# A change to a kernel

A Trainium2 kernel in raw Bass. Each change is traced through the code before it is run; then its result is given, and at the end why.

## The inputs

From the reference program:

~~~python
D_MODEL = 1024
BATCH = 1
SEQ = 512
DEPTH = 2
HEAD_DIM = 64
NSA_HEADS = 8
NSA_KV_HEADS = 2
NSA_GROUP = NSA_HEADS // NSA_KV_HEADS
SB_HEADS = 8
CMP_BLOCK = 32
CMP_STRIDE = 16
SLC_BLOCK = 64
SLC_TOPK = 16
WINDOW = 512
WIN_QBLOCK = 128
SLC_QCHUNK = 64
SB_QBLOCK = 128
D_FF = 2816
CONV_WIDTH = 3
ROPE_THETA = 10000.0
RMS_EPS = 1e-6
NEG_INF = -1e30
FORCE_BONUS = 1e4
NSA_WIDTH = NSA_HEADS * HEAD_DIM
KV_WIDTH = NSA_KV_HEADS * HEAD_DIM
SB_WIDTH = SB_HEADS * HEAD_DIM
IN_SPLITS = (NSA_WIDTH, 6 * KV_WIDTH, 3 * NSA_HEADS, 3 * SB_WIDTH, 2 * D_MODEL)
IN_WIDTH = sum(IN_SPLITS)
DEPTH_2 = 1
NA_HEADS = 8
NA_WIDTH = NA_HEADS * HEAD_DIM
NA_ROWS = 8
NA_COLS = 16
GRID_W = 64
DIL_PAIRS = ((128, 1), (512, 4), (2048, 16))
NB_GROUPS = len(DIL_PAIRS)
NB_HEADS_PER_GROUP = 4
NB_HEADS = NB_GROUPS * NB_HEADS_PER_GROUP
NB_WIDTH = NB_HEADS * HEAD_DIM
ALIBI_MAX_EXP = 8.0
LOCAL_QBLOCK = 64
N_IN = 3 * NA_WIDTH + 3 * NB_WIDTH + 2 * D_MODEL
NORM_EPS = 1e-6
def setup_inputs(seed=0):
    out = dict(first_inputs(seed))
    for name, value in second_inputs(seed + 1).items():
        if name != "x":
            out[name + "_2"] = value
    return out
def setup_inputs(seed=0):
    import zlib
    import numpy as np
    out = dict(_drawn_inputs(seed))
    spreads = {}
    factors = {'ck_pe': 28.492,
     'ck_b1': 48.519,
     'cv_pe': 4.859,
     'cv_b1': 7.888,
     'conv_b': 4.051,
     'g_post_ffn': 3.237,
     'ffn1_pre_g_2': 3.345,
     'ffn1_post_g_2': 4.931,
     'na_rpb_2': 2.773,
     'mix_post_g_2': 2.782,
     'ffn2_pre_g_2': 3.945,
     'ffn2_post_g_2': 5.8}
    for name, (base, spread) in spreads.items():
        noise = np.random.default_rng([zlib.crc32(name.encode()), seed]).standard_normal(out[name].shape)
        drawn = base * np.exp(spread * noise) if base else spread * noise
        out[name] = jnp.asarray(drawn.astype(out[name].dtype))
    for name, factor in factors.items():
        out[name] = (out[name] * factor).astype(out[name].dtype)
    return out
~~~

## The kernel

This version passes the check below. Parts that the changes do not touch are left out, as marked.

~~~python
import concourse.bass as bass
from concourse import mybir
from contextlib import ExitStack
import numpy as np
P = 128
T = 512
D = 1024
KT = D // P
TT = T // P
HD = 64
FF = 2816
FT = FF // P
FH = FT // 2
DEPTH = 2
NCMP = 31
# ... lines 16 to 32 left out
CONST_COLS, CONST_N = _columns((("ident", P), ("invfreq", 1), ("sinsign", 1), ("unused", 30), ("negtri", P), ("causal", P), ("strictneg", P),
                                ("cmpadd", TT * NCMP), ("cmpmul", TT * NCMP), ("unused_end", 8)))
CONST_FIRST = P + 2
CONST2_COLS, CONST2_N = _columns((("dist0", 3 * P), ("dist1", P), ("dist2", P), ("namask", 3 * 32), ("sel", 2 * P), ("unused", 32)))
ORDER = (1, 4, 4)
BAND = 48
TOEP = 16 * BAND
WIN = 2 * P
NA_KIND, NA_COL, NA_V = (0, 1, 1, 2), (0, 8, 24, 32), ((0, 1), (4, 5), (5, 6), (2, 3))
V_COL = (0, 16, 32, 48, 8, 24, 40)
BAND_KEY, BAND_V = (0, 64, 192, 256), ((0, 1), (4, 5), (5, 6), (2, 3))
CH = D // 512
# ... lines 45 to 50 stand in the diff
TURN_PARTS = (6.28125, 0.0019340515136718750, 2 * np.pi - 6.28125 - 0.0019340515136718750)
ROUND = 1.5 * 2.0 ** 23
PI_IN = 3.1415925
def shape_constants():
    c, c2 = np.zeros((P, CONST_N), np.float32), np.zeros((P, CONST2_N), np.float32)
    def put(name, a):
        to, (at, n) = (c, CONST_COLS[name]) if name in CONST_COLS else (c2, CONST2_COLS[name])
        to[:a.shape[0], at:at + n] = a
    r = np.arange(P)
    put("ident", np.eye(P))
# ... lines 61 to 86 left out
def build(nc, A, consts, consts2, toep, out):
# ... lines 88 to 92 left out
    with ctx:
        def sem(name):
            return ctx.enter_context(nc.semaphore(name))
        def keep(name, shape, dt=f32):
            return ctx.enter_context(nc.sbuf_tensor(name, shape, dt))
# ... lines 98 to 112 left out
        raw = keep("raw", [P, 2, 2048])
# ... lines 114 to 116 left out
        acc = keep("acc", [P, T])
# ... lines 118 to 123 left out
        ident = C("ident")
        class Region:
# ... lines 126 to 129 left out
            def get(self, name, shape, dt=f32):
                return self.stack.enter_context(nc.sbuf_tensor(name, shape, dt))
            def __exit__(self, *a):
                self.stack.__exit__(*a)
        hh = keep("hh", [P, KT, T], f32r)
        with Region() as r:
            gp_d = r.get("gp_d", [P, D])
        hl = keep("hl", [P, KT, T], f32r)
        with Region() as r:
# ... lines 139 to 160 left out
            with Region() as q:
                onhi = q.get("onhi", [P, 4, T], f32r)
                onlo = q.get("onlo", [P, 4, T], f32r)
                with Region() as n:
                    nqT = n.get("nqT", [P, 4, T])
                    kT = n.get("kT", [P, 4, T])
                    nv = n.get("nv", [P, TT, 4 * HD])
# ... lines 168 to 170 left out
                    gate = n.get("gate", [P, TT, 24])
# ... lines 172 to 193 left out
                with Region() as n:
                    yhi = n.get("yhi", [P, KT, T], f32r)
                    ylo = n.get("ylo", [P, KT, T], f32r)
# ... lines 197 to 201 left out
        with Region() as r:
# ... lines 203 to 211 left out
            with Region() as q:
# ... lines 213 to 253 left out
                with Region() as n:
                    y2hi = n.get("y2hi", [P, KT, T], f32r)
                    y2lo = n.get("y2lo", [P, KT, T], f32r)
# ... lines 257 to 261 left out
        pair = [ctx.enter_context(nc.psum_tensor(f"pair{i}", [P, 2, 512], f32)) for i in range(4)]
        bank = [pair[i // 2][:, i % 2, :] for i in range(8)]
        YSUM = bank[6]
        x_in = [sem(f"x_in{i}") for i in range(TT)]
        w_loaded = [sem("w_loaded0"), sem("w_loaded1")]
        hi_ready = sem("hi_ready")
        lo_ready = sem("lo_ready")
        tile_done = sem("tile_done")
        dve_read = sem("dve_read")
        SEMS = {}
# ... lines 272 to 278 stand in the diff
            gates_set y_set y2_hi y_ready
            aff_done conv_done gelu_done act_mul act_hi_done act_ready
            aqk_act aqk_dve av_turned av_act av_dve tab_in namask_set na_scores na_biased na_exp na_scaled na_transposed na_copied na_pv na_ohi na_ofree
            bqk_act bqk_dve dtab_set dil_scores dil_biased dil_exp dil_scaled dil_transposed dil_copied dil_pv ob_copied ln_done lse_ready lseT_done lseT_ready mx_ready aexp_done
            alpha_ready alpha_b alpha_used ob_hi ob_ready out_st""".split():
            SEMS[name] = sem(name)
        S = type("Named", (), SEMS)
        NSA = [step for t in range(4) for step in [(t, None, None)] + [(t, b, i) for b in range(2) for i in range(TT)]]
        NSA_SCORES = [k for k, step in enumerate(NSA) if step[1] is not None]
        NSA_AT = {k: a for a, k in enumerate(NSA_SCORES)}
# ... lines 289 to 307 left out
        def _(sp):
            def unit(v, s, parts):
                sp.wait_ge(lo_ready, 2 * v + s + 1)
                for dst, src in parts:
                    sp.dma_start(dst, src).then_inc(w_loaded[s], 16)
            def wide(W, c0, s):
                src = W.rearrange("(k p) c -> p k c", p=P)[:, :, bass.ds(c0, 256)]
                dst = raw[:, s, :].rearrange("p (k c) -> p k c", k=8)
                return [(dst[:, 0:4], src[:, 0:4]), (dst[:, 4:8], src[:, 4:8])]
            def twin(Wa, ca, Wb, cb, s):
# ... lines 318 to 323 stand in the diff
                src = W[k0 * P:k1 * P, c * 512:(c + 1) * 512].rearrange("(k p) c -> p k c", p=P)
                dst = raw[:, s, 0:n * 512].rearrange("p (k c) -> p k c", k=n)
                return [(dst[:, 0:2], src[:, 0:2]), (dst[:, 2:n], src[:, 2:n])]
            def row(g):
                return g.rearrange("(o d) -> o d", o=1).broadcast_to([P, D])
            def out_proj(v, s0, W):
                for j in range(4):
                    vv, s = at_unit(v, s0, j)
                    unit(vv, s, rows(W, j // 2, OUT_PARTS[j % 2], s))
            def down(v, s0, W, gp, gq_to=None, gq=None):
                n = len(DOWN_PARTS)
                for j in range(2 * n):
                    vv, s = at_unit(v, s0, j)
                    unit(vv, s, rows(W, j // n, DOWN_PARTS[j % n], s))
                    if j == 2:
                        sp.wait_ge(tile_done, 4 * v + 2 * s0)
                        sp.dma_start(gp_d[:, :], row(gp)).then_inc(S.gp_in, 16)
                if gq is not None:
                    sp.wait_ge(tile_done, 4 * v + 2 * s0 + 2 * (n + 2))
                    sp.dma_start(gq_to[:, :], row(gq)).then_inc(S.gq_in, 16)
            def gated(W, c0, Wp, kp, m, s):
                dst = raw[:, s, 0:(KT + kp) * P].rearrange("p (k c) -> p k c", k=KT + kp)
                return [(dst[:, 0:KT], W.rearrange("(k p) c -> p k c", p=P)[:, :, bass.ds(c0, P)]),
                        (dst[:, KT:KT + kp], Wp.rearrange("(k p) c -> p k c", p=P)[:, :, bass.ds(m * P, P)])]
            sp.dma_start(cst[:, 0:CONST_FIRST], consts[:, 0:CONST_FIRST]).then_inc(S.const_in, 16)
            unit(0, 0, wide(w_in[0], 0, 0))
            for i in range(TT):
                sp.dma_start(x[:, i, :], A["x"][0, i * P:(i + 1) * P, :]).then_inc(x_in[i], 16)
            for l in range(DEPTH):
                for c, name, k in ((2 * l, "conv_w", 0), (2 * l, "conv_w", 1), (2 * l + 1, "conv_w", 2), (2 * l + 1, "conv_b", None)):
                    src = A[name][l] if k is None else A[name][l, k]
                    r0 = 0 if (k == 0 or k == 2) else 44
                    sp.dma_start(crows[r0:r0 + 44, c, :], src.rearrange("(k p) -> k p", p=P)).then_inc(S.table_in, 16)
            sp.dma_start(cst[:, CONST_FIRST:], consts[:, CONST_FIRST:]).then_inc(S.const_rest, 16)
            for l in range(DEPTH):
                v0 = l * VL
                W = w_in[l]
                if l > 0:
                    unit(v0, 0, wide(W, 0, 0))
# ... lines 363 to 378 stand in the diff
                with sp.Fori(0, KT) as m:
                    unit(v0 + 6 + m, 0, gated(W, 2840 + P * m, A["w_proj_nsa"][l], 4, m, 0))
                    unit(v0 + 6 + m, 1, gated(W, 2840 + D + P * m, A["w_proj_sb"][l], 4, m, 1))
                out_proj(v0 + 14, 0, A["w_out"][l])
                sp.wait_ge(S.so_lo, 4 * l + 4)
                sp.dma_start(gp_o[:, :], row(A["g_post_mix"][l])).then_inc(S.gp_in, 16)
                sp.dma_start(gq_o[:, :], row(A["g_pre_ffn"][l])).then_inc(S.gq_in, 16)
                with sp.Fori(0, FH) as i:
                    for s in range(2):
                        unit(v0 + 16 + i, s, twin(A["w_up"][l], (2 * i + s) * P, A["w_up"][l], (2 * i + s) * P + FF, s))
# ... lines 389 to 391 left out
            def na_tables(r):
                for h in range(8):
                    src = bass.AP(tensor=toep.tensor, offset=(15 * h + 7 - r) * TOEP, ap=[[BAND, 16], [TOEP, 8], [1, BAND]])
                    sp.dma_start(tab[16 * r:16 * r + 16, h], src).then_inc(S.tab_in, 16)
            with sp.Fori(0, FH) as i:
                for s in range(2):
                    unit(v2 + i, s, twin(A["ffn1_w_gate_2"][0], (2 * i + s) * P, A["ffn1_w_up_2"][0], (2 * i + s) * P, s))
            down(v2 + 11, 0, A["ffn1_w_down_2"][0], A["ffn1_post_g_2"][0], gq_f, A["mix_pre_g_2"][0])
            W = w_in2[0]
            for u, (v, s) in enumerate(DIL_UNITS):
                unit(v, s, wide(W, 1536 + 768 * (u % 3) + 256 * (u // 3), s))
                if u == 1:
                    sp.wait_ge(tile_done, 2 * (DEPTH * UL + 34))
# ... lines 405 to 408 left out
            for u, (v, s) in enumerate(NA_UNITS):
                unit(v, s, wide(W, (0, 1024, 512)[u // 2] + 256 * (u % 2), s))
            with sp.Fori(0, KT) as m:
                unit(v2 + 24 + m, 1, gated(W, (m + 30) * P, A["w_branch_a_2"][0], 4, m, 1))
                unit(v2 + 25 + m, 0, gated(W, (m + 38) * P, A["w_branch_b_2"][0], 6, m, 0))
            out_proj(v2 + 32, 1, A["w_out_2"][0])
            sp.wait_ge(tile_done, 2 * (DEPTH * UL + 65))
            sp.dma_start(gp_2[:, :], row(A["mix_post_g_2"][0])).then_inc(S.gp_in, 16)
            sp.dma_start(gq_2[:, :], row(A["ffn2_pre_g_2"][0])).then_inc(S.gq_in, 16)
            with sp.Fori(0, FH) as i:
                for s in range(2):
                    unit(v2 + 34 + i + (1 + s) // 2, (1 + s) % 2, twin(A["ffn2_w_gate_2"][0], (2 * i + s) * P, A["ffn2_w_up_2"][0], (2 * i + s) * P, (1 + s) % 2))
# ... lines 421 to 426 left out
        def _(pool):
            pool.memset(warm[:, 0:1], 0.0).then_inc(lo_ready, 2)
            def rest(v, s):
                pool.wait_ge(hi_ready, 2 * v + s + 1)
                pool.tensor_tensor(wlo[:, s, :], raw[:, s, :], whi[:, s, :].bitcast(f32), ALU.subtract).then_inc(lo_ready, 1)
# ... lines 432 to 454 left out
            for m, home in enumerate(homes, 1):
# ... lines 456 to 458 left out
        def _(act):
            def upper(v, s, first=False):
                act.wait_ge(w_loaded[s], 32 * (v + 1))
                if not first:
                    act.wait_ge(tile_done, 4 * v + 2 * s - 2)
                act.activation(whi[:, s, :], raw[:, s, :], ACT.Copy).then_inc(hi_ready, 1)
            def tile(v, s, mt):
                act.wait_ge(tile_done, 4 * v + 2 * s + mt + 1)
# ... lines 467 to 469 left out
            def token_done(v, s, b, c, i):
                if i < TT - 1:
                    act.wait_ge(S.tok_done, 6 * b + 3 * c + i + 1)
                else:
                    act.wait_ge(tile_done, 4 * v + 2 * s + 2)
# ... lines 475 to 494 left out
            def pre_upper(m, i, s0):
                for h in range(2):
                    act.wait_ge(S.turned, 8 * m + 2 * i + h + 1)
                    act.activation(hh[:, 4 * h:4 * h + 4, i * P:(i + 1) * P],
                                   bank[4 * h + held(s0, i)][:, :].rearrange("p (k c) -> p k c", k=4), ACT.Copy).then_inc(S.hh_ready, 1)
# ... lines 500 to 528 left out
            def merge(v, s, yb, gab, yn):
                act.wait_ge(S.y_set, yn + 1)
                for b, (vv, ss) in enumerate(((v, s), (v + s, 1 - s))):
                    tile(vv, ss, 0)
                    act.activation(gab[b][:, :], bank[2 * ss][:, :], ACT.Sigmoid).then_inc(S.gates_set, 1)
                    upper(vv + 1, ss)
                act.wait_ge(S.y_set, yn + 2)
                act.activation(yb, YSUM[:, :], ACT.Copy).then_inc(S.y2_hi, 1)
            act.dma_start(posi[:, :], A["positions"].broadcast_to([P, T])).then_inc(S.pos_in, 16)
            act.dma_start(gq_s[:, :], A["g_pre_mix"][0].rearrange("(o d) -> o d", o=1).broadcast_to([P, D])).then_inc(S.gq_in, 16)
            for l in range(DEPTH):
                for kv, name in enumerate(("ck", "cv")):
# ... lines 541 to 556 left out
            act.activation(peT[:, :, :], bank[4][:, 0:4 * CMPL].rearrange("p (a c) -> p a c", a=4), ACT.Copy)
            act.activation(convc[:, :], bank[5][:, 0:CONVN], ACT.Copy).then_inc(S.tables_copied, 1)
# ... lines 559 to 562 left out
            act.dma_start(bass.AP(tensor=toep.tensor, offset=0, ap=[[TOEP, 120], [TOEP // 2, 2], [1, TOEP // 2]]),
                          acc[0:120, 0:TOEP // 2].rearrange("p (o c) -> p o c", o=1).broadcast_to([120, 2, TOEP // 2])).then_inc(S.toep_zero, 16)
            with act.Fori(0, DEPTH) as l:
# ... lines 566 to 568 left out
                def turned(v, s, mt, scale):
                    r = len(rope)
                    tile(v, s, mt)
                    if r >= 2:
                        act.wait_ge(S.rope_done, 7 * l + r - 1)
                    for qd in range(4):
                        to = 32 * (qd ^ 1)
                        o = act.activation(rs[to:to + 32, r % 2], bank[2 * s + mt][32 * qd:32 * qd + 32, :], ACT.Copy, scale=scale)
                    o.then_inc(S.rs_ready, 1)
                    rope.append(r)
                for i in range(2):
                    for mt in range(2):
                        turned(v0, i, mt, QSCALE)
                        if mt == 0:
                            upper(v0 + 1, i)
                turned(v0 + 1, 0, 0, 1.0)
                upper(v0 + 2, 0)
# ... lines 586 to 598 stand in the diff
                        o = act.activation(kT[(1 - g) * HD:(2 - g) * HD, 2 + b], kT[g * HD:(g + 1) * HD, b], ACT.Copy)
                o.then_inc(S.k_exchanged, 1)
                def sb_qk(c, s):
                    tile(v0 + 3 + c, s, 0)
# ... lines 603 to 610 stand in the diff
                o.then_inc(S.cmp_act, 1)
                sb_qk(0, 1)
                act.wait_ge(S.cmp_out, l + 1)
                act.activation(kcT[:, 0], bank[4][:, 0:NCMP], ACT.Copy)
                for g in range(2):
                    act.activation(kcT[(1 - g) * HD:(2 - g) * HD, 1], bank[4][g * HD:(g + 1) * HD, 0:NCMP], ACT.Copy)
                act.activation(vc[:, :, :], bank[4][0:NCMP, 64:192].rearrange("p (a c) -> p a c", a=2), ACT.Copy).then_inc(S.cmp_ready, 1)
                sb_qk(1, 0)
                act.wait_ge(S.cs_masked, l + 1)
                act.activation(cs[:, :, :], cs[:, :, :], ACT.Exp).then_inc(S.cs_exp, 1)
                sb_qk(1, 1)
                def sb_v(s):
                    tile(v0 + 5, s, 0)
                    act.activation(sv[:, 0:2, s * 256:(s + 1) * 256], bank[7][:, :].rearrange("p (i c) -> p i c", i=2), ACT.Copy).then_inc(S.sqk_act, 1)
                def nsa_exp(a):
# ... lines 626 to 630 left out
                    for hf in range(2):
                        o = act.activation(nP[:, a % 3, hf, 0:w], pair[a % 2][:, hf, 0:w], ACT.Exp,
                                           bias=nstat[:, 0, 2 * a + hf:2 * a + hf + 1], accum_out=nstat[:, 1, 2 * a + hf:2 * a + hf + 1])
                    o.then_inc(S.nsa_exp, 1)
                def nsa_copy(k):
# ... lines 636 to 639 left out
                    act.activation(nPT[:, k % 2, :, 0:w], pair[2][:, :, 0:w], ACT.Copy).then_inc(S.nsa_copied, 1)
                def nsa_upper(t):
                    act.wait_ge(S.nsa_pv, NK * l + 9 * t + 9)
                    act.activation(onhi[:, t], bank[6][:, :], ACT.Copy).then_inc(S.nsa_ohi, 1)
# ... lines 644 to 657 left out
                def sb_softplus(n):
# ... lines 659 to 663 left out
                    act.activation(e, pair[n % 3][:, :, 0:w], ACT.Abs)
# ... lines 665 to 668 left out
                def sb_upper(t):
                    act.wait_ge(S.spv_done, SBN * l + TT * t + TT)
                    act.activation(oshi[:, t], bank[6 + t % 2][:, :], ACT.Copy).then_inc(S.so_hi, 1)
                sb_softplus(0)
                for n in range(SBN):
# ... lines 674 to 679 left out
                    act.activation(sW[:, n % 3, :, 0:w], pair[n % 3][:, :, 0:w], ACT.Exp).then_inc(S.w_ready, 1)
# ... lines 681 to 684 left out
                with act.Fori(0, KT) as m:
                    merge(v0 + 6 + m, 0, yhi[:, bass.ds(m, 1)].rearrange("p o t -> p (o t)"), (ga, gb), 8 * l + m)
                by_tokens(v0 + 14, 0, len(OUT_PARTS), 2 * l)
                with act.Fori(0, FH) as i:
                    for s in range(2):
                        v = v0 + 16 + i
                        f = 2 * i + s
                        for mt, dst in ((0, tg), (1, tu)):
# ... lines 693 to 697 left out
                            act.activation(dst[:, 0], bank[2 * s + mt][:, :], ACT.Identity,
# ... lines 699 to 702 left out
                        act.activation(a1hi[:, bass.ds(f, 1)].rearrange("p o t -> p (o t)"), tu[:, 1], ACT.Copy).then_inc(S.act_hi_done, 1)
                by_tokens(v0 + 27, 0, len(DOWN_PARTS), 2 * l + 1)
            act.wait_ge(S.toep_zero, 16)
# ... lines 706 to 709 left out
            def ffn2(u0, f0):
                with act.Fori(0, FH) as i:
                    for q in range(2):
# ... lines 713 to 719 left out
                        act.activation(a2hi[:, bass.ds(2 * i + q, 1)].rearrange("p o t -> p (o t)"), tu[:, 1], ACT.Copy).then_inc(S.act_hi_done, 1)
            ffn2(0, DEPTH * FT)
            by_tokens(v2 + 11, 0, len(DOWN_PARTS), 2 * DEPTH)
            def dil_exp(a):
# ... lines 724 to 726 left out
                for hf in range(2):
                    for m, i in enumerate(tiles):
# ... lines 729 to 732 left out
            for u in range(9):
# ... lines 734 to 737 left out
                if c < 2:
                    act.activation((bqT, bkT)[c][:, g, 0].rearrange("p (r l) -> p r l", r=dil),
                                   bank[2 * s][:, :].rearrange("p (l r) -> p r l", r=dil), ACT.Copy,
                                   scale=QSCALE if c == 0 else 1.0).then_inc(S.bqk_act, 1)
                else:
                    to = bv0[:, 0:2] if g == 0 else bv[:, g - 1, 0:2]
                    act.activation(to, bank[2 * s][:, :].rearrange("p (i c) -> p i c", i=2), ACT.Copy).then_inc(S.bqk_act, 1)
# ... lines 745 to 747 left out
                if u == 0:
                    act.wait_ge(S.const2_in, 16)
                    for h in range(4):
                        act.activation(dtab0[:, h], C2("dist0"), ACT.Copy, scale=-SLOPES[h])
                if u == 1:
                    for h in range(8):
                        o = act.activation(dtab[:, h], C2(f"dist{1 + h // 4}"), ACT.Copy, scale=-SLOPES[4 + h])
                    o.then_inc(S.dtab_set, 1)
                if u == 4:
                    act.wait_ge(S.bqk_dve, 3)
                    act.activation(bv0[0:HD, 4:7], bv0[HD:P, 0:3], ACT.Copy).then_inc(S.bqk_act, 1)
            def dil_copy(a):
# ... lines 760 to 762 left out
                act.activation(bPT[:, a % 2], bank[4 + a % 2][:, :].rearrange("p (h c) -> p h c", h=2), ACT.Copy).then_inc(S.dil_copied, 1)
            def back_in_order(u):
                dil = ORDER[u // 2]
                act.wait_ge(S.dil_pv, DIL_END[u])
                act.activation(ob[:, u].rearrange("p (l r) -> p r l", r=dil),
                               bank[6 + u % 2][:, :].rearrange("p (r l) -> p r l", r=dil), ACT.Copy).then_inc(S.ob_copied, 1)
# ... lines 769 to 777 left out
            def alpha_upper(t):
                act.wait_ge(S.alpha_used, t + 1)
                act.activation(obhi[:, t], bank[4 + t % 2][:, :], ACT.Copy).then_inc(S.ob_hi, 1)
# ... lines 781 to 786 left out
            def turned_values(j):
                act.wait_ge(S.av_turned, j + 1)
                act.activation(av[:, j], bank[6][:, :], ACT.Copy).then_inc(S.av_act, 1)
            for u, (v, s) in enumerate(NA_UNITS):
                tile(v, s, 0)
                if u < 2:
                    act.activation(aqT[:, 2 * u].rearrange("p (i r c) -> p r i c", i=TT, r=8),
                                   bank[2 * s][:, :].rearrange("p (r i c) -> p r i c", i=TT, r=8), ACT.Copy, scale=QSCALE).then_inc(S.aqk_act, 1)
                else:
                    to = (avT, akT)[u // 2 - 1][:, 2 * (u % 2)]
                    act.activation(to.rearrange("p (c r) -> p r c", r=8), bank[2 * s][:, :].rearrange("p (r c) -> p r c", r=8), ACT.Copy).then_inc(S.aqk_act, 1)
# ... lines 798 to 808 left out
                if u == 0:
                    act.wait_ge(S.lseT_done, 1)
                    for g in range(3):
                        dil = ORDER[g]
                        o = act.activation(lseT[:, g].rearrange("p (l r) -> p r l", r=dil),
                                           bank[4 + g][0:4, :].rearrange("p (r l) -> p r l", r=dil), ACT.Copy)
# ... lines 815 to 823 left out
            def na_copy(a):
# ... lines 825 to 827 left out
                act.activation(aPT[:, a % 2], bank[4 + a % 2][:, :].rearrange("p (h c) -> p h c", h=2), ACT.Copy).then_inc(S.na_copied, 1)
            def na_upper(t):
                act.wait_ge(S.na_pv, 4 * t + 4)
                act.activation(oahi[:, t], bank[6 + t % 2][:, :], ACT.Copy).then_inc(S.na_ohi, 1)
# ... lines 832 to 838 left out
            with act.Fori(0, KT) as m:
# ... lines 840 to 844 left out
        def _(dve):
            def tile(v, s, mt):
                dve.drain()
                dve.wait_ge(tile_done, 4 * v + 2 * s + mt + 1)
            def diagonal(m, i):
# ... lines 850 to 852 left out
                dve.tensor_scalar(diag[:, i % 2], ident, root2[:, i:i + 1], None, ALU.mult).then_inc(S.diag_set, 1)
            def lower(m, i, s0):
                for h in range(2):
                    dve.wait_ge(S.hh_ready, 8 * m + 2 * i + h + 1)
                    dve.tensor_tensor(hl[:, 4 * h:4 * h + 4, i * P:(i + 1) * P], bank[4 * h + held(s0, i)][:, :].rearrange("p (k c) -> p k c", k=4),
                                      hh[:, 4 * h:4 * h + 4, i * P:(i + 1) * P].bitcast(f32), ALU.subtract).then_inc(S.h_ready, 1)
            def by_tokens(s0, n, b, gp, scale=1.0, last=False):
# ... lines 860 to 869 left out
                dve.drain().then_inc(dve_read, n)
# ... lines 871 to 886 left out
            def merged(v, s, yn, hi, lo, gab):
                for b, (vv, ss) in enumerate(((v, s), (v + s, 1 - s))):
                    tile(vv, ss, 1)
                    dve.wait_ge(S.gates_set, 2 * yn + b + 1)
                    dve.tensor_tensor(tmp[:, b], bank[2 * ss + 1][:, :], gab[b][:, :], ALU.mult).then_inc(dve_read, 1)
# ... lines 892 to 896 left out
            dve.memset(acc[:, :], 0.0).then_inc(S.zeros_set, 1)
            dve.memset(warm[:, 1:2], 0.0).then_inc(dve_read, 2)
# ... lines 899 to 903 left out
            dve.tensor_copy(ident_bf[:, :], ident)
# ... lines 905 to 909 left out
            def reduced(dst, turn, add):
# ... lines 911 to 915 left out
                src = ang
                for part in TURN_PARTS:
                    dve.drain()
                    dve.scalar_tensor_tensor(dst[:, :], trn[:, :], -part, src[:, :], ALU.mult, ALU.add)
                    src = dst
                dve.drain()
                if add:
                    dve.tensor_scalar(dst[:, :], dst[:, :], add, None, ALU.add)
                    dve.drain()
                dve.tensor_scalar(dst[:, :], dst[:, :], PI_IN, -PI_IN, ALU.min, ALU.max).then_inc(S.ang_ready, 1)
# ... lines 926 to 949 left out
            with dve.Fori(0, DEPTH) as l:
# ... lines 951 to 953 left out
                def roped(v, s, mt, scale, out, last_read):
                    r = len(rope)
                    tile(v, s, mt)
                    dve.wait_ge(S.rs_ready, 7 * l + r + 1)
                    o = dve.scalar_tensor_tensor(tmp[:, 0], bank[2 * s + mt][:, :], scale, cosT[:, :], ALU.mult, ALU.mult)
                    if last_read:
                        o.then_inc(dve_read, 1)
                    dve.tensor_tensor(tmp[:, 1], rs[:, r % 2], sinT[:, :], ALU.mult)
                    dve.drain()
                    dve.tensor_tensor(out, tmp[:, 0], tmp[:, 1], ALU.add).then_inc(S.rope_done, 1)
# ... lines 964 to 969 left out
                tile(v0 + 1, 0, 1)
                def with_pe(dst, src, kv, first):
                    pe_row = peT[:, bass.ds(2 * l + kv, 1), first:first + 16].broadcast_to([P, CMPL, 16])
                    return dve.tensor_tensor(dst.rearrange("p (n c) -> p n c", c=16), src.rearrange("p (n c) -> p n c", c=16), pe_row, ALU.add)
                with_pe(kvA[:, 0], kvB[:, 0], 0, 0)
                dve.drain()
                with_pe(kvB[:, 0], kvB[:, 0], 0, 16)
                with_pe(kvA[:, 1], bank[1][:, :], 1, 0)
# ... lines 978 to 988 stand in the diff
                    dve.drain().then_inc(dve_read, 1)
                def sb_v(s):
                    tile(v0 + 5, s, 1)
                    dve.tensor_copy(sv[:, 2:4, s * 256:(s + 1) * 256], bank[7][:, :].rearrange("p (i c) -> p i c", i=2)).then_inc(S.sqk_dve, 1)
                    dve.drain().then_inc(dve_read, 1)
                sb_qk(0, 0)
                sb_qk(0, 1)
                sb_qk(1, 0)
# ... lines 997 to 1015 left out
                dve.wait_ge(S.gate_ready, l + 1)
                dve.tensor_tensor(cstat[:, 2].rearrange("p (h i) -> p h i", i=TT), cstat[:, 2].rearrange("p (h i) -> p h i", i=TT),
                                  gate[:, :, :].rearrange("p i (h b) -> p h i b", b=3)[:, :, :, 0], ALU.mult)
# ... lines 1019 to 1022 left out
                def nsa_max(a):
                    w = (NSA[NSA_SCORES[a]][2] + 1) * P
                    dve.wait_ge(S.nsa_scores, NA_ * l + a + 1)
                    dve.tensor_reduce(nstat[:, 0, 2 * a:2 * a + 2], pair[a % 2][:, :, 0:w], AX.X, ALU.max, negate=True).then_inc(S.nsa_max, 1)
                def nsa_scale(a):
# ... lines 1028 to 1032 left out
                    for hf in range(2):
                        pr = nP[:, a % 3, hf, 0:w]
                        g0 = 3 * (2 * t + hf) + 1 + b
                        o = dve.tensor_scalar(pr, pr, nstat[:, 2, 2 * a + hf:2 * a + hf + 1], gate[:, i, g0:g0 + 1], ALU.mult, ALU.mult)
                    o.then_inc(S.nsa_scaled, 1)
                def cmp_copy(k):
# ... lines 1039 to 1041 left out
                    dve.tensor_copy(nPT[0:NCMP, k % 2, :, :], pair[2][0:NCMP, :, :]).then_inc(S.nsa_copied, 1)
# ... lines 1043 to 1059 left out
                def sb_sums(n):
# ... lines 1061 to 1066 left out
                    dve.scalar_tensor_tensor(L[:, :, 0:w], pair[n % 3][:, :, 0:w], 0.0, sE[n % 2][:, :, 0:w], ALU.max, ALU.add).then_inc(S.L_ready, 1)
# ... lines 1068 to 1081 left out
                with dve.Fori(0, KT) as m:
# ... lines 1083 to 1085 left out
                with dve.Fori(0, FH) as i:
                    for s in range(2):
                        v = v0 + 16 + i
                        f = 2 * i + s
                        for mt, dst in ((0, tg), (1, tu)):
# ... lines 1091 to 1094 left out
                            dve.scalar_tensor_tensor(dst[:, 0, 1:T], ps[:, 0:T - 1], convc[:, bass.ds(at + 44, 1)], dst[:, 0, 1:T], ALU.mult, ALU.add)
                            dve.drain()
                            o = dve.scalar_tensor_tensor(dst[:, 0, 2:T], ps[:, 0:T - 2], convc[:, bass.ds(at, 1)], dst[:, 0, 2:T], ALU.mult, ALU.add)
                            o.then_inc(S.conv_done, 1)
                        dve.drain().then_inc(dve_read, 1)
# ... lines 1100 to 1107 left out
            def ffn2(u0, f0):
                with dve.Fori(0, FH) as i:
                    for q in range(2):
# ... lines 1111 to 1115 left out
                        dve.drain().then_inc(dve_read, 1)
# ... lines 1117 to 1121 left out
            def dil_bias(a):
# ... lines 1123 to 1127 left out
                for hf in range(2):
                    for m, i in enumerate(tiles):
# ... lines 1130 to 1133 left out
                        o = dve.tensor_tensor_reduce(bP[:, a % 3, hf, m * P:m * P + n], pair[(a + 1) % 2][:, hf, m * P:m * P + n], far,
                                                     -1.0, 3e38, ALU.add, ALU.min, bstat[:, 0, col:col + 1])
                o.then_inc(S.dil_biased, 1)
            for u in range(9):
# ... lines 1138 to 1151 left out
                dve.drain().then_inc(dve_read, 1)
# ... lines 1153 to 1175 left out
            def na_bias(a):
# ... lines 1177 to 1181 left out
                for hf in range(2):
                    o = dve.tensor_tensor_reduce(aP[:, a % 3, hf].rearrange("p (c r) -> p c r", r=8), pair[(a + 1) % 2][:, hf, 0:WIN].rearrange("p (c r) -> p c r", r=8),
# ... lines 1184 to 1188 left out
            for u, (v, s) in enumerate(NA_UNITS):
# ... lines 1190 to 1207 left out
                dve.drain().then_inc(dve_read, 1)
# ... lines 1209 to 1254 left out
            with dve.Fori(0, KT) as m:
# ... lines 1256 to 1261 left out
        def _(pe):
            wh = [whi[:, s, :] for s in range(2)]
            wl = [wlo[:, s, :] for s in range(2)]
            def opened(v, s):
                pe.wait_ge(lo_ready, 2 * v + s + 3)
                pe.wait_ge(dve_read, 2 * v + s + 1)
            def three(out, wt, inp, start, stop, swap=False):
                for a, b, first, last in ((0, 0, True, False), (0, 1, False, False), (1, 0, False, True)):
                    l, r = (inp[a], wt[b]) if swap else (wt[a], inp[b])
                    o = pe.matmul(out, l, r, start=start and first, stop=stop and last)
                return o
            def cols(s, pattern, k, c0, n, **sizes):
                return [w[s].rearrange("p (k c) -> p k c", k=pattern)[:, k, c0:c0 + n] for w in (wh, wl)]
            def dense(v, s, inp, nk, width, tiles, ready=None):
                opened(v, s)
                if ready is not None:
                    for j, (k, ki) in enumerate(tiles[0][1]):
                        ready(ki)
                        for b, _, c0 in tiles:
                            wt = [w[s][:, k * width + c0:k * width + c0 + P] for w in (wh, wl)]
                            o = three(bank[b][:, :], wt, [inp[0][:, ki], inp[1][:, ki]], j == 0, j == nk - 1)
                            if j == nk - 1:
                                o.then_inc(tile_done, 1)
                    return
                for b, ks, c0 in tiles:
                    for j, (k, ki) in enumerate(ks):
                        wt = [w[s][:, k * width + c0:k * width + c0 + P] for w in (wh, wl)]
                        o = three(bank[b][:, :], wt, [inp[0][:, ki], inp[1][:, ki]], j == 0, j == len(ks) - 1)
                    o.then_inc(tile_done, 1)
            H = (hh, hl)
            def two_tiles(v, s, inp=H, ready=None):
                ks = [(k, k) for k in range(KT)]
                dense(v, s, inp, KT, 256, [(2 * s, ks, 0), (2 * s + 1, ks, P)], ready)
            def gated(v, s, src, nk):
                opened(v, s)
                for b, at, inp, n in ((2 * s, 0, H, KT), (2 * s + 1, KT, src, nk)):
                    for k in range(n):
                        wt = [w[s][:, (at + k) * P:(at + k + 1) * P] for w in (wh, wl)]
                        o = three(bank[b][:, :], wt, [inp[0][:, k], inp[1][:, k]], k == 0, k == n - 1)
                    o.then_inc(tile_done, 1)
            def tokens_major(v, s, n, c0, outs, order=None):
                for i in range(TT):
                    b, at = outs(i)
                    for k in range(KT):
                        inp = [(t[:, k, i * P:(i + 1) * P] if order is None else order(t, k, i)) for t in H]
                        wt = [w[s][:, k * 256 + c0:k * 256 + c0 + n] for w in (wh, wl)]
                        o = three(bank[b][:, at:at + n], wt, inp, k == 0, k == KT - 1, swap=True)
                    yield i, o
            def v_tiles(v, s, order=None, between=None):
                opened(v, s)
                for i, o in tokens_major(v, s, 256, 0, lambda i: (2 * s + i // 2, (i % 2) * 256), order):
                    if i % 2 == 1:
                        o.then_inc(tile_done, 1)
                    if i == 1 and between is not None:
                        between()
# ... lines 1317 to 1321 left out
            def by_tokens(v, s0, parts, b, inp, ready):
                n = len(parts)
                for j in range(2 * n):
                    c, (k0, k1) = j // n, parts[j % n]
                    vv, s = at_unit(v, s0, j)
                    opened(vv, s)
                    if c == 0:
                        ready(k1 - 1)
                    for i in range(TT):
                        if j == 0 and i == 2:
                            pe.wait_ge(dve_read, 2 * v + s0 + 2)
                        for k in range(k0, k1):
                            wt = [w[s][:, (k - k0) * 512:(k - k0 + 1) * 512] for w in (wh, wl)]
                            o = three(bank[4 * c + held(s0, i)][:, :], wt, [t[:, k, i * P:(i + 1) * P] for t in inp],
                                      k == 0, k == parts[-1][1] - 1, swap=True)
                        if i == TT - 1:
                            o.then_inc(tile_done, 2)
# ... lines 1339 to 1358 left out
            for i in range(TT):
                for h in range(CH):
                    pe.wait_ge(S.xg_ready, 2 * i + h + 1)
                    for k in range(4):
                        at = h * 512 + k * P
                        o = pe.transpose(bank[4 * h + held(0, i)][:, k * P:(k + 1) * P], xg_s[:, i % XG, at:at + P], ident)
# ... lines 1365 to 1368 left out
            for a in range(2 * DEPTH):
                pe.transpose(bank[4][:, a * CMPL:(a + 1) * CMPL], perows[:, a, :], ident[0:CMPL, 0:CMPL])
            for c in range(4):
                o = pe.transpose(bank[5][:, 88 * c:88 * (c + 1)], crows[:, c, :], ident[0:88, 0:88])
            o.then_inc(S.tables_t, 1)
            for l in range(DEPTH):
                v0 = l * VL
                base = lambda c, l=l: l * c
                two_tiles(v0, 0, H, h_tiles(2 * l))
# ... lines 1378 to 1396 stand in the diff
                        for kv in range(2):
                            src = (kvA if p < 16 else kvB)[rows, kv].rearrange("p (n c) -> p n c", c=16)
                            src = src[:, 0:NCMP, p] if p < 16 else src[:, 1:NCMP + 1, p - 16]
                            o = pe.matmul(bank[6 + g][kv * HD:(kv + 1) * HD, 0:NCMP], w1[rows, kv, p, :], src,
                                          start=p == 0, stop=p == CMPL - 1)
                o.then_inc(S.cmp_hid, 1)
                all_k = [(k, k) for k in range(KT)]
                dense(v0 + 3, 1, H, KT, 256, [(2, all_k, 0)])
                pe.wait_ge(S.cmp_act, l + 1)
                dense(v0 + 3, 1, H, KT, 256, [(3, all_k, P)])
# ... lines 1407 to 1415 left out
                pe.wait_ge(S.gate_ready, l + 1)
                pe.wait_ge(dve_read, UL * l + 8)
                pe.wait_ge(S.k_exchanged, l + 1)
# ... lines 1419 to 1425 left out
                def sb_v(t, j):
                    s, i = t // 2, 2 * (t % 2) + j // 4
                    if j == 0 and t % 2 == 0:
                        opened(v0 + 5, s)
                    if j == 0 and t > 0:
                        pe.wait_ge((S.sqk_dve, S.sqk_act)[t % 2], 6 * l + 5 + (t - 1) // 2)
                    for k in range(2 * (j % 4), 2 * (j % 4) + 2):
                        wt = [w[s][:, k * 256:k * 256 + 256] for w in (wh, wl)]
                        o = three(bank[7][:, (i % 2) * 256:(i % 2) * 256 + 256], wt, [x_[:, k, i * P:(i + 1) * P] for x_ in H], k == 0, k == KT - 1, swap=True)
                    if j == 7:
                        o.then_inc(tile_done, 1)
                def nsa_score(a):
# ... lines 1438 to 1441 left out
                    for hf in range(2):
                        rows = slice(hf * HD, (hf + 1) * HD)
                        pe.matmul(pair[a % 2][:, hf, 0:w], nqT[rows, t, i * P:(i + 1) * P],
                                  kT[rows, b + (2 if hf != t // 2 else 0), 0:w], start=True, stop=False)
                    for hf in range(2):
                        o = pe.matmul(pair[a % 2][:, hf, i * P:w], ident_bf[:, :], causal_bf[:, :], start=False, stop=True)
                    o.then_inc(S.nsa_scores, 1)
                def nsa_transpose(k):
# ... lines 1450 to 1452 left out
                    if b is None:
                        pe.wait_ge(S.cs_probs, l + 1)
                        for hf in range(2):
                            for i in range(TT):
                                o = pe.transpose(pair[2][0:NCMP, hf, i * P:(i + 1) * P], cs[:, (2 * t + hf) * TT + i, :], ident)
                    else:
                        a = NSA_AT[k]
                        pe.wait_ge(S.nsa_scaled, NA_ * l + a + 1)
                        for hf in range(2):
                            for j in range(i + 1):
                                o = pe.transpose(pair[2][:, hf, j * P:(j + 1) * P], nP[:, a % 3, hf, j * P:(j + 1) * P], ident)
                    o.then_inc(S.nsa_transposed, 1)
                def nsa_values(k):
# ... lines 1466 to 1473 left out
                    else:
                        at = b * 2 * HD + (t // 2) * HD
                        for j in range(i + 1):
                            for hf in range(2):
                                o = pe.matmul(ob_[hf * HD:(hf + 1) * HD, i * P:(i + 1) * P], nv[:, j, at:at + HD],
# ... lines 1479 to 1486 left out
                pe.wait_ge(S.v_ready, l + 1)
                pe.wait_ge(S.v_ready_dve, l + 1)
# ... lines 1489 to 1499 left out
                def z_scores(n):
# ... lines 1501 to 1503 left out
                    for hf in range(2):
                        rows = slice(hf * HD, (hf + 1) * HD)
                        pe.matmul(pair[n % 3][:, hf, 0:w], skT[rows, t, j * P:(j + 1) * P], sqT[rows, t, j * P:T], start=True, stop=False)
                    for hf in range(2):
                        o = pe.matmul(pair[n % 3][:, hf, 0:P], ident_bf[:, :], strict_bf[:, :], start=False, stop=True)
                    o.then_inc(S.z_done, 1)
                def z_minus_sums(n):
                    t, j, w = sb_step(n)
                    pe.wait_ge(S.L_ready, SBN * l + n + 1)
                    if j < TT - 1:
                        pe.wait_ge(S.Ls_ready, (TT - 1) * 4 * l + (TT - 1) * t + TT - 1 - j)
                        for hf in range(2):
                            pe.matmul(pair[n % 3][:, hf, P:w], negones[:, :], sLs[:, (n - 1) % 3, hf, 0:w - P], start=False, stop=True, skip_group_check=True)
                    for hf in range(2):
                        o = pe.matmul(pair[n % 3][:, hf, 0:w], C("negtri"), sL[:, n % 2, hf, 0:w], start=False, stop=True, skip_group_check=True)
# ... lines 1519 to 1547 left out
                with pe.Fori(0, KT) as m:
# ... lines 1549 to 1554 left out
                with pe.Fori(0, FH) as i:
                    for s in range(2):
                        two_tiles(v0 + 16 + i, s, H, h_tiles(2 * l + 1) if s == 0 else None)
# ... lines 1558 to 1561 left out
            def ffn2_up(u0, m):
                with pe.Fori(0, FH) as i:
                    for q in range(2):
                        two_tiles(v2 + i + (u0 + q) // 2, (u0 + q) % 2, H, h_tiles(m) if q == 0 else None)
# ... lines 1566 to 1575 left out
            def dil_score(a):
# ... lines 1577 to 1579 left out
                for m, i in enumerate(tiles):
                    k0, n = (BAND_KEY[i], WIN) if g == 0 else (P * i, P)
                    for hf in range(2):
                        rows = slice(hf * HD, (hf + 1) * HD)
                        o = pe.matmul(pair[(a + 1) % 2][:, hf, m * P:m * P + n], bqT[rows, g, t, i * P:(i + 1) * P], bkT[rows, g, t, k0:k0 + n], start=True, stop=True)
# ... lines 1585 to 1589 left out
            for u, (v, s) in enumerate(DIL_UNITS):
                g, c = u // 3, u % 3
                if c < 2:
                    two_tiles(v, s, H, h_tiles(5) if u == 0 else None)
                else:
                    v_tiles(v, s, place(ORDER[g]), first_score if u == 8 else None)
            def dil_transpose(a):
# ... lines 1597 to 1599 left out
                for hf in range(2):
                    for b in range(2):
                        at = hf * WIN + b * P
                        o = pe.transpose(bank[4 + a % 2][:, at:at + P], bP[:, a % 3, hf, b * P:(b + 1) * P], ident)
# ... lines 1604 to 1636 left out
            def na_score(a):
# ... lines 1638 to 1640 left out
                for hf in range(2):
                    rows = slice(hf * HD, (hf + 1) * HD)
                    pe.matmul(pair[(a + 1) % 2][:, hf, 0:WIN], aqT[rows, t, i * P:(i + 1) * P], akT[rows, t, 8 * NA_COL[i]:8 * NA_COL[i] + WIN], start=True, stop=False)
                for hf in range(2):
                    mask = namask_bf[:, NA_KIND[i]].rearrange("p (c o) -> p c o", o=1).broadcast_to([P, 32, 8])
                    o = pe.matmul(pair[(a + 1) % 2][:, hf, 0:WIN].rearrange("p (c r) -> p c r", r=8), ident_bf[:, :], mask, start=False, stop=True)
# ... lines 1647 to 1654 left out
            ks = [(k, k) for k in range(KT)]
# ... lines 1656 to 1743 left out
def kernel(**inputs):
# ... lines 1745 to 1753 left out
    toep = nc.dram_tensor("toeplitz_tables", (120 * TOEP,), mybir.dt.float32, kind="Internal").ap()
# ... lines 1755 to 1757 left out
~~~

## The check

Each version is built for the chip and then run in the instruction-level simulator with its race detector on. The run must end, and the outputs must be finite and agree with the reference within bounds. A version can fail by a data race, a semaphore race, a deadlock, NaN or inf, wrong values, a read of memory that it has not written, or a refusal by the build. The simulator fills memory that was never written with NaN and refuses most reads of bytes that still belong to an earlier tile.

## Change 1, to the kernel above

~~~diff
--- before.py
+++ after.py
@@ -45,6 +45,8 @@
 OUT_PARTS = ((0, 4), (4, 8))
 DOWN_PARTS = ((0, 4), (4, 8), (8, 12), (12, 15), (15, 18), (18, 22))
 XG = 3
+VG = 2 * P + 24
+VG_PARTS = ((0, 7), (7, 8))
 CONVN = DEPTH * 4 * 2 * FT
 TABLE_DMAS = DEPTH * (4 + 2 * 3)
 TWO_PI = 2 * np.pi
@@ -272,7 +274,7 @@
         for name in """const_in const_rest const2_in table_in pos_in gp_in gq_in zeros_set toep_zero toep_filled
             tables_t tables_copied ang_ready sin_done tables_ready negones_set
             tok_done sq0_done sq1_done half_set root1_done root2_done x_ready xg_ready diag_set turned hh_ready h_ready
-            rs_ready rope_done k_exchanged cmp_in kvAB_ready v_ready v_ready_dve gateT_set gate_t gate_ready
+            rs_ready rope_done k_exchanged cmp_in kvAB_ready v_ready v_ready_dve gate_ready
             cmp_hid cmp_act cmp_out cmp_ready cs_done cs_masked cs_exp cs_probs
             nsa_scores nsa_max nsa_exp nsa_scaled nsa_transposed nsa_copied nsa_pv nsa_ohi nsa_ofree
             sqk_act sqk_dve z_done l_done L_ready Ls_ready arg_done w_ready spv_done so_hi so_lo
@@ -318,6 +320,11 @@
                 dst = raw[:, s, :].rearrange("p (k t c) -> p k t c", k=8, t=2)
                 return [(dst[:, :, i], W.rearrange("(k p) c -> p k c", p=P)[:, :, bass.ds(c, P)])
                         for i, (W, c) in enumerate(((Wa, ca), (Wb, cb)))]
+            def valued(W, ks, s):
+                k0, k1 = ks
+                src = W[k0 * P:k1 * P, :].rearrange("(k p) c -> p k c", p=P)
+                dst = raw[:, s, 0:(k1 - k0) * VG].rearrange("p (k c) -> p k c", k=k1 - k0)
+                return [(dst[:, :, 0:P], src[:, :, 896:1024]), (dst[:, :, P:VG], src[:, :, 1152:1304])]
             def rows(W, c, ks, s):
                 k0, k1 = ks
                 n = k1 - k0
@@ -363,16 +370,14 @@
                 unit(v0, 1, wide(W, 256, 1))
                 unit(v0 + 1, 0, wide(W, 512, 0))
                 unit(v0 + 1, 1, twin(W, 768, W, 1024, 1))
-                unit(v0 + 2, 0, twin(W, 896, W, 1152, 0))
+                unit(v0 + 2, 0, valued(W, VG_PARTS[0], 0))
                 sp.wait_ge(S.h_ready, 16 * l + 8)
                 sp.wait_ge(S.tables_ready, 1)
                 for kv, name in enumerate(("ck", "cv")):
                     for d in range(2):
                         sp.dma_start(w1[d * HD:(d + 1) * HD, kv], A[name + "_w1"][l].rearrange("(p d) h -> d p h", d=HD)).then_inc(S.cmp_in, 16)
                     sp.dma_start(w2[kv * HD:(kv + 1) * HD, :], A[name + "_w2"][l]).then_inc(S.cmp_in, 16)
-                dst = raw[:, 1, :].rearrange("p (k c) -> p k c", k=8)[:, :, 0:24]
-                src = W[:, 1280:1304].rearrange("(k p) c -> p k c", p=P)
-                unit(v0 + 2, 1, [(dst[:, 0:4], src[:, 0:4]), (dst[:, 4:8], src[:, 4:8])])
+                unit(v0 + 2, 1, valued(W, VG_PARTS[1], 1))
                 with sp.Fori(0, 3) as i:
                     for s in range(2):
                         unit(v0 + 3 + i, s, wide(W, 1304 + 512 * i + 256 * s, s))
@@ -586,13 +591,12 @@
                 for mt in range(2):
                     turned(v0 + 1, 1, mt, 1.0)
                 upper(v0 + 2, 1)
-                tile(v0 + 2, 0, 0)
-                act.activation(nv[:, 0:2, :], bank[0][:, :].rearrange("p (i c) -> p i c", i=2), ACT.Copy).then_inc(S.v_ready, 1)
                 upper(v0 + 3, 0)
                 tile(v0 + 2, 1, 1)
-                act.wait_ge(S.toep_zero, 16)
-                act.activation(acc[0:24, :], bank[2][0:24, :], ACT.Sigmoid).then_inc(S.gateT_set, 1)
+                act.activation(nv[:, 0:2, :], pair[2][:, :, 0:2 * P], ACT.Copy).then_inc(S.v_ready, 1)
                 upper(v0 + 3, 1)
+                act.activation(gate[:, 0:2, :], pair[2][:, :, 2 * P:VG], ACT.Sigmoid)
+                act.activation(gate[:, 2:4, :], pair[3][:, :, 2 * P:VG], ACT.Sigmoid).then_inc(S.gate_ready, 1)
                 act.wait_ge(S.rope_done, 7 * l + 7)
                 for b in range(2):
                     for g in range(2):
@@ -603,8 +607,6 @@
                     act.activation((sqT, skT)[c][:, 2 * s], bank[2 * s][:, :], ACT.Copy, scale=QSCALE if c == 0 else 1.0).then_inc(S.sqk_act, 1)
                     upper(v0 + 4 + c, s)
                 sb_qk(0, 0)
-                act.wait_ge(S.gate_t, l + 1)
-                act.activation(gate[:, :, :], bank[5][:, :].rearrange("p (a c) -> p a c", a=TT)[:, :, 0:24], ACT.Copy).then_inc(S.gate_ready, 1)
                 act.wait_ge(S.cmp_hid, l + 1)
                 for g in range(2):
                     o = act.activation(hid[:, g * NCMP:(g + 1) * NCMP], bank[6 + g][:, 0:NCMP], ACT.Gelu_apprx_tanh, bias=cb1[:, bass.ds(l, 1)])
@@ -978,11 +980,10 @@
                 with_pe(kvB[:, 1], bank[1][:, :], 1, 16).then_inc(dve_read, 1)
                 for mt in range(2):
                     roped(v0 + 1, 1, mt, 1.0, kT[:, mt], mt == 1)
-                tile(v0 + 2, 0, 1)
-                dve.tensor_copy(nv[:, 2:4, :], bank[1][:, :].rearrange("p (i c) -> p i c", i=2)).then_inc(S.v_ready_dve, 1)
-                dve.drain().then_inc(dve_read, 1)
-                dve.drain().then_inc(dve_read, 1)
+                dve.drain().then_inc(dve_read, 2)
                 dve.drain().then_inc(S.kvAB_ready, 1)
+                tile(v0 + 2, 1, 1)
+                dve.tensor_copy(nv[:, 2:4, :], pair[3][:, :, 0:2 * P]).then_inc(S.v_ready_dve, 1)
                 def sb_qk(c, s):
                     tile(v0 + 3 + c, s, 1)
                     dve.tensor_scalar((sqT, skT)[c][:, 2 * s + 1], bank[2 * s + 1][:, :], QSCALE if c == 0 else 1.0, None, ALU.mult).then_inc(S.sqk_dve, 1)
@@ -1378,19 +1379,18 @@
                 two_tiles(v0, 1)
                 two_tiles(v0 + 1, 0)
                 two_tiles(v0 + 1, 1)
-                v_tiles(v0 + 2, 0)
-                opened(v0 + 2, 1)
-                for k in range(KT):
-                    wt = [w[1][:, k * 256:k * 256 + 24] for w in (wh, wl)]
-                    o = three(bank[2][0:24, :], wt, [hh[:, k], hl[:, k]], k == 0, k == KT - 1)
-                o.then_inc(tile_done, 2)
+                for s, (k0, k1) in enumerate(VG_PARTS):
+                    opened(v0 + 2, s)
+                    for i in range(TT):
+                        for k in range(k0, k1):
+                            wt = [w[s][:, (k - k0) * VG:(k - k0 + 1) * VG] for w in (wh, wl)]
+                            o = three(pair[2 + i // 2][:, i % 2, 0:VG], wt, [t[:, k, i * P:(i + 1) * P] for t in H], k == 0, k == KT - 1, swap=True)
+                    o.then_inc(tile_done, 2)
                 two_tiles(v0 + 3, 0)
-                pe.wait_ge(S.gateT_set, l + 1)
                 pe.wait_ge(S.kvAB_ready, l + 1)
                 pe.wait_ge(S.cmp_in, 96 * (l + 1))
-                for i in range(TT):
-                    o = pe.transpose(bank[5][:, i * P:(i + 1) * P], acc[:, i * P:(i + 1) * P], ident)
-                o.then_inc(S.gate_t, 1)
+                pe.wait_ge(S.gate_ready, l + 1)
+                pe.wait_ge(S.v_ready_dve, l + 1)
                 for p in range(CMPL):
                     for g in range(2):
                         rows = slice(g * HD, (g + 1) * HD)
~~~

### Trace

1. The diff, hunk by hunk.
   - Constants: `VG = 280`, `VG_PARTS = ((0, 7), (7, 8))`.
   - Semaphores: `gateT_set` and `gate_t` go; `gate_ready` stays.
   - SP: new `valued` fills `raw[:, s, 0:n*280]`; it replaces `twin` for unit (v0+2, 0) and the 24-column load for (v0+2, 1).
   - ACT, first hunk: `nv[:, 0:2]` now comes from `pair[2]` (banks 4, 5) and gates from `pair[2]`/`pair[3]`; the sigmoid into `acc` and the `toep_zero` wait go.
   - ACT, second hunk: the `gate_t` wait and the bank 5 copy go.
   - DVE: `dve_read` +2 and `kvAB_ready` move before the copy; `nv[:, 2:4]` comes from `pair[3]` (banks 6, 7).
   - PE: the value and gate matmuls merge into banks 4 to 7; the four `acc` transposes go; waits for `gate_ready` and `v_ready_dve` come in.

2. Space and columns. Part 0 holds 7 × 280 = 1960 of 2048 columns of a raw slot, part 1 holds 280. Source columns 896:1024 (128) and 1152:1304 (152) give 280. The old `twin` gave 896:1024 then 1152:1280, and gates were 1280:1304. So columns 0:256 are the old value order and 256:280 the gates. `upper` still copies all 2048 columns; columns 1960:2048 of slot 0 and 280:2048 of slot 1 hold older weights, written whole by `wide` in (v0 + 1, 0) and by `twin` in (v0 + 1, 1). No unwritten bytes are read.

3. DMA counts. `valued` returns two parts, so 32 per unit, matching `act.wait_ge(w_loaded[s], 32 * (v + 1))`. The slot is free by `sp.wait_ge(lo_ready, 2 * v + s + 1)`: `lo_ready` starts at 2 and unit (v-1, s) raises it to exactly that. For k = 1 the rearranged shape is [128, 1, c] on both sides.

4. PE accumulation. For s = 0, each i runs k = 0..6 into bank 4+i; for s = 1, k = 7. `k == 0` starts and `k == KT - 1` stops, so part 1 only adds. Could one group's start clear another's partial sum? The Trainium skill's PSUM page says a starting matmul clears written-bits over its whole 2 KiB bank. Each i has its own bank and nothing else writes banks 4 to 7 between parts, so no sum is lost. The output is 280 fp32 = 1120 bytes, within one bank. With `swap=True` the token block is stationary and 280 weight columns move, so rows are tokens; the gate needs no transpose.

5. `tile_done`. It is 4(v0+2) on entry, +2 after part 0, +2 after part 1. `upper(v0 + 3, 0)` waits 4(v0+3) − 2 = 4(v0+2)+2: met by part 0. `tile(v0 + 2, 1, 1)` waits 4(v0+2)+4, and `upper(v0 + 3, 1)` the same value. Totals per unit match the old 1+1+2.

6. `dve_read`. It starts at 2. After `roped(..., mt == 1)` for (v0+1, 1) it is 2(v0+2)+2 = 2v0+6; the drain makes it 2v0+8 early. `opened(v0+3, 0)` needs 2v0+7 and writes banks 0 and 1; `dense(v0 + 3, 1, ...)` needs 2v0+8 and writes 2 and 3. Does the early credit free a bank still read? Unit v0+2 no longer uses banks 0 to 3, and DVE's last reads there belong to v0+1, before the drain. ACT's reads by `turned(v0 + 1, ...)` precede `upper(v0 + 3, ...)` in its FIFO, and `opened` waits on `lo_ready` from that unit. The later `pe.wait_ge(dve_read, UL * l + 8)` no longer implies the `nv` copy, but PE has waited `v_ready_dve` by then.

7. Banks 4 to 7 before the new writes. At l = 0, banks 4 and 5 held the `perows` and `crows` transposes, read by ACT before its layer loop; `opened(v0+2, 0)` depends on `upper` later in that FIFO, and on DVE's `with_pe`, which uses the copied `peT`. Hidden-state transposes also use these banks; the first `two_tiles` takes `h_tiles(2 * l)`, whose body is left out, but it guards the whole of `hh`/`hl` that the matmul consumes, and DVE's `lower` reads the banks to make them.

8. Banks 4 to 7 afterwards. PE writes `bank[6 + g]` for the compression. Before that it waits `gate_ready` (the last ACT read; the `pair[2]` reads precede it in ACT's FIFO) and `v_ready_dve` (DVE's `pair[3]` read). `bank[4]` for `cmp_out` follows. Every write after read is closed.

9. ACT and DVE on `pair[3]`. DVE reads columns 0:256 of banks 6 and 7; ACT reads 256:280 of the same banks. Both are released by the same `tile_done`. Does anything order them? No semaphore does. The PSUM page says two engines on one bank and quadrant in the same cycle collide, reads with reads included. By time: ACT first does 512 elements of `pair[2]`, about 0.6 µs, then `upper(v0 + 3, 1)` over 2048 elements, near 1.9 µs, then the `pair[2]` gates. DVE's 512-element copy costs roughly (120+512)/0.96 ≈ 0.66 µs. DVE is already waiting: `opened(v0 + 2, 1)` needs its (v0+1, 1) credit, leaving only drains. DVE is finished some 2 µs before ACT reaches bank 6. The two reads change no bytes, so there is no value hazard; a bank conflict needs overlap that this timing does not give. It stays the open risk.

10. Deadlock. Part 1 needs `upper(v0 + 2, 1)`, which waits on its own weight load and on (v0+1, 1). `two_tiles(v0 + 3, 0)` needs `upper(v0 + 3, 0)`, released by part 0. ACT's `gate_ready` depends on part 1 and `upper(v0 + 3, 1)`, whose load waits only on the lower half of (v0+2, 1). PE waits `gate_ready` after those. No cycle.

11. Removed waits. `toep_zero` guarded ACT's write to `acc`, which is gone; the later `act.wait_ge(S.toep_zero, 16)` before filling stays. Other users of `acc` may lie in left-out lines. `gateT_set`/`gate_t` go with both ends. `kvAB_ready` still follows a drain after the `with_pe` writes.

12. `gate` readers. DVE waits `gate_ready` at l + 1 before `cstat`; the two sigmoid writes complete in ACT FIFO order, with the increment on the second. Shapes [128, 2, 24] agree.

13. Forecast: arithmetic, counts and bank reuse close. The riskiest new access is ACT's gate read of `pair[3]` beside DVE's value copy; later overwriting is closed by `pe.wait_ge(S.v_ready_dve, l + 1)` with `gate_ready`, while read-against-read rests on the intervening `upper(v0 + 3, 1)`. A pass is expected, with a bank conflict as the main alternative.

Verdict before the run: it passes the check (chance of passing: 77 in 100).

### Result

The version failed with a data race.

~~~text
PsumBankConflict: PSUM bank conflict (core 0): Activation READ(pair3) and the earlier DVE READ(pair3) both use PSUM bank 6, partitions 0-31, and nothing orders them: the earlier instruction is DVE instruction #70 and engine Activation is only synchronized with DVE instructions through #67.
Prior Instruction I-3491 : DVE TensorCopy wait:S[tile_done]>=R[DVE_tmp_3488] out=[dt.float32@nv_set+512:[[1024, 128], [1, 512]]] in=[dt.float32@pair3_set:[[1024, 128], [512, 2], [1, 256]]]  update:S[v_ready_dve]++1
Current Instruction I-1219 : ACT Activation out=[dt.float32@gate_set+48:[[96, 128], [1, 48]]] in=[dt.float32@pair3_set+256:[[1024, 128], [512, 2], [1, 24]], 0, 1, 0] func=ActivationFunctionType.Sigmoid  update:S[gate_ready]++1
~~~

## Trying a fix

Step 9 found this: DVE's `nv[:, 2:4]` copy (I-3491, DVE #70) and ACT's `gate[:, 2:4]` read (I-1219) share bank 6, while ACT is synchronized only through DVE #67. ACT must wait for that copy's `v_ready_dve` before reading `pair[3]`.

~~~diff
--- before.py
+++ after.py
@@ -597,4 +597,5 @@
                 upper(v0 + 3, 1)
                 act.activation(gate[:, 0:2, :], pair[2][:, :, 2 * P:VG], ACT.Sigmoid)
+                act.wait_ge(S.v_ready_dve, l + 1)
                 act.activation(gate[:, 2:4, :], pair[3][:, :, 2 * P:VG], ACT.Sigmoid).then_inc(S.gate_ready, 1)
                 act.wait_ge(S.rope_done, 7 * l + 7)
~~~

`v_ready_dve` rises once per layer on the copy itself, so `l + 1` orders banks 6 and 7. The copy needs part 1's `tile_done` and earlier ACT work, never the waiting sigmoid, so no cycle forms. The first sigmoid reads only banks 4 and 5. Any left-out users of `acc`, formerly ordered by the removed `toep_zero` wait, could hide a second fault; a pass remains likely. Chance of passing: 86 in 100.

The patched version passed the check.

The pass confirms that no second fault hid behind the first in this check; the patched version was not run on a chip. The forecast's doubt about users of `acc` was a guess at left-out lines. The wait cures the fault and gives up any overlap between the second sigmoid and the copy. DVE could instead wait for `gate_ready` before its `pair[3]` copy, which would hold that copy until ACT's gate reads end.

## Why change 1 failed

The Trainium skill's PSUM page gives the rule: two engines on one bank and quadrant in the same cycle collide, reads with reads included. Before the change, the two value reads used banks 0 and 1 and the gate sigmoid bank 2, so separate banks kept them apart.

On a chip, overlapping reads would raise `PSUM_COLLISION` and mostly return wrong data. The estimated spacing suggests they seldom overlap, but nothing enforces it; not run.

The trace in hindsight. Step 9 found the exact pair and answered its own question, "Does anything order them? No semaphore does." It then leaned on time, though it kept the conflict as the open risk: "DVE is finished some 2 µs before ACT reaches bank 6." That treats estimated durations as an order. The check runs with a race detector, and the skill's PSUM page asks for a semaphore guard by bank and quadrant; the estimate supplies no guard. The estimate also assumes DVE starts promptly, which nothing that ACT waits for ensures. Step 9's "leaving only drains" is false: `roped` puts the (v0+1, 1) credit on its first operation, so two `tensor_tensor` operations still follow it. Its "no value hazard" is false too: the reads change no bytes, but colliding reads mostly return wrong data.

The printed code was enough. ACT's waits between the shared release and the `pair[3]` sigmoid are those of `upper(v0 + 3, 1)`: `w_loaded[1]` and the same `tile_done` value. Neither depends on the copy. The PE waits on `gate_ready` and `v_ready_dve` order later writes against both reads, not the reads against each other, so step 13's reliance on the intervening `upper` was misplaced.

To carry over. When a change lets two different engines access the same PSUM bank and quadrant, reads included, look for semaphores that order one access after the other, directly or through other engines; disjoint columns and estimated timing do not order them.
